# A change to a kernel

A Trainium2 kernel in raw Bass. Each change is traced through the code before it is run; then its result is given, and at the end why.

## The inputs

From the reference program:

~~~python
D_MODEL = 1024
BATCH = 1
SEQ = 512
DEPTH = 1
D_INNER = 2 * D_MODEL
D_ATTN = D_INNER // 2
D_SSM = D_INNER - D_ATTN
SB_HEAD_DIM = 64
SB_HEADS = D_ATTN // SB_HEAD_DIM
SSM_HEAD_DIM = 64
SSM_HEADS = D_SSM // SSM_HEAD_DIM
SSM_GROUPS = 2
SSM_STATE = 128
CONV_WIDTH = 4
SSD_CHUNK = 128
Q_BLOCK = 128
NORM_EPS = 1e-6
D_XBC = D_SSM + 2 * SSM_GROUPS * SSM_STATE
D_PROJ = 4 * D_ATTN + D_XBC + SSM_HEADS + D_SSM
DT_MIN = 1e-3
DT_MAX = 1e-1
DEPTH_2 = 2
N_MIXERS = 2
RWKV_HEAD = 64
RWKV_HEADS = D_MODEL // RWKV_HEAD
DECAY_LORA = 64
AAA_LORA = 64
MV_LORA = 32
GATE_LORA = 160
GN_EPS = 64e-5
N_RWKV_BRANCHES = 6
ATT_HEADS = 16
QK_HEAD = 64
V_HEAD = 64
Q_LORA = 256
KV_LORA = 128
IDX_HEADS = 8
IDX_DIM = 64
TOPK_MAX = 256
DSA_IN = Q_LORA + KV_LORA + IDX_DIM + IDX_HEADS
REL_BUCKETS = 32
REL_MAX_DIST = 128
D_FF = 2816
CONV_W = 3
DN_ALPHA = (2 * DEPTH_2) ** 0.25
DN_BETA = (8 * DEPTH_2) ** -0.25
LN_EPS = 1e-5
_drawn_inputs = setup_inputs
def setup_inputs(seed=0):
    out = dict(first_inputs(seed))
    for name, value in second_inputs(seed + 1).items():
        if name != "x":
            out[name + "_2"] = value
    return out
def setup_inputs(seed=0):
    import zlib
    import numpy as np
    out = dict(_drawn_inputs(seed))
    spreads = {}
    factors = {'conv_b': 6.389,
     'd_skip': 3.56,
     'rwkv_w1_2': 4.648,
     'rwkv_w2_2': 4.692,
     'rwkv_a0_2': 5.624,
     'rwkv_k_k_2': 8.0,
     'rwkv_k_a_2': 4.902,
     'rwkv_lnx_g_2': 8.0,
     'rwkv_lnx_b_2': 8.0,
     'dsa_q_norm_g_2': 8.0,
     'dsa_kv_norm_g_2': 8.0,
     'dsa_kidx_g_2': 8.0,
     'dsa_kidx_b_2': 8.0,
     'ffn_conv_b_2': 6.081}
    for name, (base, spread) in spreads.items():
        noise = np.random.default_rng([zlib.crc32(name.encode()), seed]).standard_normal(out[name].shape)
        drawn = base * np.exp(spread * noise) if base else spread * noise
        out[name] = jnp.asarray(drawn.astype(out[name].dtype))
    for name, factor in factors.items():
        out[name] = (out[name] * factor).astype(out[name].dtype)
    return out
~~~

## The kernel

This version passes the check below. Parts that the changes do not touch are left out, as marked.

~~~python
import numpy as np
import concourse.bass as bass
from concourse import mybir
from contextlib import ExitStack
P = 128
T = 512
D = 1024
KT = D // P
NB = T // P
HD = 64
H = D // HD
D_SSM = 1024
# ... lines 13 to 20 left out
NEG = -1e30
C0 = float(np.exp(-0.5))
BAND = T + P
TAKEN = -3e38
EXP_UP = 1 + 2e-6
SB_W = [T - P * i for i in range(NB)]
SB_AT = [0, 512, 1024, 896]
SB_N = 1280
# ... lines 29 to 42 left out
def square_constants():
# ... lines 44 to 48 left out
    pair = [(p >> (i + 1) == f >> (i + 1)) & (((p >> i) & 1) == 1) & (((f >> i) & 1) == 0) for i in range(6)]
    first_t = (p >> 1 == f >> 1) & ((p & 1) == 0) & ((f & 1) == 1)
    beside = lambda a, b: np.concatenate([np.asarray(a, np.float32), np.asarray(b, np.float32)], axis=1)
    out["lt_le64"] = beside(p < f, p <= f)
    out["first64"] = beside(pair[0], first_t)
    out["ident64"], out["pairs64_0"], out["pairs64_1"], out["pairs64_2"] = (
        beside(p == f, p == f), beside(pair[1], pair[2]), beside(pair[3], pair[4]), beside(pair[5], p == f))
    return np.concatenate([np.asarray(out[m], np.float32) for m in MATS], axis=1)
def late_constant():
    out = np.zeros((P, SB_N), np.float32)
    p, f = np.arange(P)[:, None], np.arange(P)[None, :]
    for i in range(NB):
# ... lines 61 to 67 stand in the diff
    return (np.arange(BUCKETS)[:, None] == b[None, :]).astype(np.float32)
def head_selectors():
    channel, head = np.arange(D)[:, None] // HD, np.arange(H)[None, :]
    one = (channel == head).astype(np.float32)
    return one.reshape(KT, P, H).transpose(1, 0, 2).reshape(P, KT * H), one.T
ORDER = ["xT", "cols", "squares", "late", "bucket1h", "w_ada", "w_q", "w_k", "w_v", "w_in", "w_z", "w_dt", "w_out", "w_rkv", "w_w1", "w_a1",
         "w_g1", "w_w2", "w_a2", "w_g2", "w_o", "d_in", "d_uq", "d_widx", "d_uk", "d_uv", "d_qidx", "d_wo", "rel_bias",
         "up0", "up1", "down0", "down1"]
def program(nc, A, out, stop=None, dump=None):
# ... lines 77 to 85 left out
    def sem(name):
        section.append(nc.alloc_semaphore(name))
        return section[-1]
# ... lines 89 to 92 left out
    with ctx:
        F = [sb(f"act{i}", [P, KT, T]) for i in range(5)]
# ... lines 95 to 97 left out
        small = sb("small", [P, 256])
        mod = sb("mod", [P, 24])
        stat = sb("stat", [P, 2, T])
# ... lines 101 to 117 left out
        PS = ctx.enter_context(nc.psum_tensor("banks", [P, 8, T], f32))
        late = sb("late", [P, SB_N])
        aux = sb("aux", [P, 3584])
        ctx.callback(give_up, 0)
        restore("first")
        def col(name, i):
            return cols[:, COL_AT[name] + i:COL_AT[name] + i + 1]
        def mat(name):
            return squares[:, MAT_AT[name] * P:MAT_AT[name] * P + P]
# ... lines 127 to 129 left out
        def planned(array, n_tiles, k_tiles, n_cols=P):
            for n in n_tiles:
                for k in range(0, k_tiles, 8):
                    w = min(8, k_tiles - k)
                    plan.append((array[n, :, k * n_cols:(k + w) * n_cols], w * n_cols))
# ... lines 135 to 138 left out
        planned(A["w_ada"], range(16, 24), 8)
        planned(A["w_in"], range(20), 8)
        planned(A["w_dt"], range(1), 8, 16)
        planned(A["w_z"], range(8), 8)
        planned(A["w_out"], range(16), 8)
        planned(A["w_rkv"], range(24), 8)
        planned(A["w_w1"], range(1), 8, 64)
        planned(A["w_a1"], range(1), 8, 64)
        planned(A["w_g1"], range(2), 8, 80)
# ... lines 148 to 157 stand in the diff
        weight_loaded = [nc.alloc_semaphore(f"weight_loaded{i}") for i in range(RING)]
        weight_used = nc.alloc_semaphore("weight_used")
        stored = nc.alloc_semaphore("out_stored")
        at = {"issued": 0, "used": 0, "ahead": 0}
        def next_chunk(pe):
            i = at["used"]
            pe.wait_ge(weight_loaded[i % RING], 16 * (i // RING + 1))
            at["used"] += 1
            at["ahead"] = max(0, at["ahead"] - 1)
            return ring[:, i % RING, :]
        def run_stage(*programs):
            with nc.Block() as block:
                @block.tensor
                def _(pe):
                    for p in programs:
                        p["tensor"](pe)
                @block.vector
                def _(dve):
                    for p in programs:
                        p["vector"](dve)
                @block.scalar
                def _(act):
                    for p in programs:
                        p["scalar"](act)
                @block.sync
                def _(sp):
                    stream(sp)
        def gemm_program(name, n_tiles, k_tiles, rhs, evac, n_cols=P, prepare=None, rhs_ready=None):
            per = -(-k_tiles // 8)
            first = at["used"] + at["ahead"]
# ... lines 188 to 223 left out
        def gemm(*args, **kw):
            run_stage(gemm_program(*args, **kw))
        def split_program(name, k_tiles, rhs, evac, prepare=None, rhs_ready=None):
            x_high, x_low, w_high, w_low = open_split(name, 7, 2)
            first = at["used"] + at["ahead"]
# ... lines 229 to 232 left out
            def tensor(pe):
                for k in range(k_tiles):
# ... lines 235 to 238 left out
                    for n in range(8):
                        high, low = (w[:, k % 2, n * P:(n + 1) * P] for w in (w_high, w_low))
# ... lines 241 to 280 left out
        def split_chain(name, *jobs):
            x_high, x_low, w_high, w_low = open_split(name, 7, 2)
            first = at["used"] + at["ahead"]
# ... lines 284 to 289 left out
            def tensor(pe):
                for s, (job, k) in enumerate(steps):
# ... lines 292 to 296 left out
                    for n in range(8):
                        if k == 0 and g:
                            pe.wait_ge(taken, 8 * (g - 1) + n + 1)
                        if job.get("tokens"):
                            left, right = slice(n // 2 * P, (n // 2 + 1) * P), slice(n % 2 * T, (n % 2 + 1) * T)
# ... lines 302 to 304 left out
                        else:
                            high, low = (w[:, s % 2, n * P:(n + 1) * P] for w in (w_high, w_low))
# ... lines 307 to 361 left out
        def stream(sp):
            while at["issued"] < min(len(plan), at["used"] + RING):
                i = at["issued"]
                src, w = plan[i]
                if i >= RING:
                    sp.wait_ge(weight_used, i - RING + 1)
                sp.dma_start(ring[:, i % RING, 0:w], src).then_inc(weight_loaded[i % RING], 16)
                at["issued"] += 1
        def norm_program(name, x, n_tiles, n_channels, eps, gain, write, centered=False, bias=None, scratch=None, turn=0):
            summed, squared, eps_set, fixed = sem(name + "_summed"), sem(name + "_squared"), sem(name + "_eps_set"), sem(name + "_fixed")
            centred, rooted, scaled, shifted = sem(name + "_centred"), sem(name + "_rooted"), sem(name + "_scaled"), sem(name + "_shifted")
# ... lines 373 to 378 left out
                        mm = nc.tensor.matmul(means, mat("ones"), x(i), start=i == 0, stop=i == n_tiles - 1)
# ... lines 380 to 382 left out
                    mm = nc.tensor.matmul(squares_sum, mat("ones"), sq(i), start=i == 0, stop=i == n_tiles - 1)
# ... lines 384 to 420 left out
        def norm(*args, **kw):
            run_stage(norm_program(*args, **kw)[0])
        def loads(name, pairs):
            loaded = sem(name)
            with nc.Block() as block:
                @block.scalar
                def _(act):
                    for dst, src in pairs:
                        act.dma_start(dst, src).then_inc(loaded, 16)
                    act.wait_ge(loaded, 16 * len(pairs))
                @block.sync
                def _(sp):
                    stream(sp)
        def copy_act(dst):
            return lambda eng, n, bank: nc.scalar.copy(dst(n), bank)
        def copy_dve(dst):
            return lambda eng, n, bank: nc.vector.tensor_copy(dst(n), bank)
# ... lines 438 to 444 left out
                    def _(sp):
                        sp.dma_start(dump, ap).then_inc(w, 16)
                        for i in range(RING):
                            sp.wait_ge(weight_loaded[i], 16 * len(range(i, at["issued"], RING)))
                        sp.wait_ge(w, 16)
                raise Stop
        def rows(t):
            return lambda i: t[:, i, :]
# ... lines 453 to 457 left out
        squared, summed, rooted, fixed, eps_set = (sem("norm_in_" + n) for n in ("squared", "summed", "rooted", "fixed", "eps_set"))
        scaled, shifted = sem("norm_in_scaled"), sem("norm_in_shifted")
        root, fix, eps_col, sq = stat[:, 0, :], stat[:, 1, :], small[:, 250:251], F[3]
# ... lines 461 to 470 left out
                mm = nc.tensor.matmul(PS[:, bank, at_col + n:at_col + n + 1], row_of(n), mat("ones")[:, 0:1], start=True, stop=True, skip_group_check=True)
# ... lines 472 to 479 left out
                mm = nc.tensor.matmul(PS[:, 5, :], mat("ones"), sq[:, i, :], start=i == 0, stop=i == KT - 1)
# ... lines 481 to 557 left out
        z_ready, z_copied, size_ready, exped, logged = (sem("sb_" + n) for n in ("z_ready", "z_copied", "size", "exp_done", "log_done"))
# ... lines 559 to 645 left out
                nc.vector.tensor_copy(ident_r, mat("ident")).then_inc(mats_ready, 1)
# ... lines 647 to 704 left out
            def _(sp):
                stream(sp)
        restore("after_sb")
        checkpoint("o", o[:, :, :])
        def conv_program(name, n_tiles, rhs, taps, w_col, b_col, dst, pair_out=None, split=None):
# ... lines 710 to 787 left out
                def _(dve):
                    nc.vector.tensor_tensor(dst, a, b, ALU.mult)
                @block.sync
                def _(sp):
                    stream(sp)
# ... lines 793 to 802 left out
        flat = lambda t: t[:, :, :].rearrange("p a b -> p (a b)")
# ... lines 804 to 809 left out
        first = at["used"]
        with nc.Block() as block:
            @block.tensor
            def _(pe):
                w = next_chunk(pe)
                for b in range(NB):
                    for k in range(8):
                        mm = nc.tensor.matmul(PS[:, 0, b * H:(b + 1) * H], h[:, k, b * P:(b + 1) * P], w[:, k * H:(k + 1) * H], start=k == 0, stop=k == 7)
                mm.then_inc(weight_used, 1)
            @block.scalar
            def _(act):
                nc.scalar.activation(by_block(ea_), over_blocks("a_log"), ACT.Exp).then_inc(dt_act, 1)
                act.wait_ge(dt_step, 2)
                nc.scalar.activation(m_, m_, ACT.Exp).then_inc(dt_act, 1)
                act.wait_ge(dt_act, 2)
                nc.scalar.activation(m_, m_, ACT.Ln, bias=1.0).then_inc(dt_act, 1)
            @block.vector
            def _(dve):
                dve.wait_ge(weight_used, first + 1)
                nc.vector.tensor_tensor(by_block(z_), by_block(PS[:, 0, 0:64]), over_blocks("dt_bias"), ALU.add).then_inc(dt_step, 1)
                dve.wait_ge(dt_step, 1)
                nc.vector.tensor_scalar(m_, z_, 80.0, None, ALU.min).then_inc(dt_step, 1)
                dve.wait_ge(dt_act, 3)
                nc.vector.tensor_tensor(dt_, m_, z_, ALU.max).then_inc(dt_step, 1)
                dve.wait_ge(dt_step, 3)
                nc.vector.scalar_tensor_tensor(out=da_, in0=dt_, scalar=-1.0, in1=ea_, op0=ALU.mult, op1=ALU.mult).then_inc(dt_step, 1)
            @block.sync
            def _(sp):
                stream(sp)
        y = F[5]
        state = sdt[:, 512:1536]
        acum, total, cend, etot = sdt[:, 320:336], sdt[:, 336:352], sdt[:, 352:368], sdt[:, 368:384]
# ... lines 842 to 849 left out
            def _(dve):
                nc.vector.memset(state, 0.0).then_inc(zeroed, 1)
# ... lines 852 to 860 left out
                    nc.tensor.matmul(PS[:, 0, 16:32], mat("ones"), da_c, start=True, stop=True).then_inc(cums, 1)
                    for i in range(8):
                        mm = nc.tensor.transpose(PS[:, 1 + i // 4, i % 4 * P:(i % 4 + 1) * P], xs[:, i, t0:t1], mat("ident"))
# ... lines 864 to 866 left out
                        nc.tensor.transpose(PS[:, 3, g * P:(g + 1) * P], bc[:, g, t0:t1], mat("ident"))
# ... lines 868 to 963 left out
                def _(dve):
                    nc.vector.tensor_tensor(dst[:, :, 1:T], x[:, :, 0:T - 1], x[:, :, 1:T], ALU.subtract)
                    nc.vector.tensor_scalar(dst[:, :, 0:1], x[:, :, 0:1], -1.0, None, ALU.mult)
                @block.sync
                def _(sp):
                    stream(sp)
# ... lines 970 to 976 left out
                def _(pe):
                    for n in range(8):
                        if n >= 4:
                            pe.wait_ge(taken, n - 3)
                        for j, (w, hid) in enumerate(parts):
                            mm = nc.tensor.matmul(PS[:, n % 4, :], w[:, n * P:(n + 1) * P], hid, start=j == 0, stop=j == len(parts) - 1)
                        mm.then_inc(ready, 1)
# ... lines 984 to 989 left out
                    def _(act):
                        run(act)
                else:
                    @block.vector
                    def _(dve):
                        run(dve)
# ... lines 996 to 1047 left out
        key_sums, rooted, inverted, spread, key_unit = sem("key_sums"), sem("key_rooted"), sem("key_inverted"), sem("key_spread"), sem("key_unit")
        restarted, summed, centred, gain_less, k_scaled = sem("restarted"), sem("log_summed"), sem("log_centred"), sem("gain_less"), sem("k_scaled")
# ... lines 1050 to 1167 left out
            def _(dve):
                nc.vector.memset(S_, 0.0).then_inc(s_zero, 1)
# ... lines 1170 to 1180 left out
        with nc.Block() as block:
# ... lines 1182 to 1306 left out
            def _(dve):
                def take_gram(i, n, x):
# ... lines 1309 to 1317 left out
                    bank, dst = (2 * x, with_b[c % 4]) if n in (1, 3) else (2 * x, with_k[c % 4])
# ... lines 1319 to 1403 left out
        with nc.Block() as block:
# ... lines 1405 to 1465 left out
            def _(pool):
                for n in range(8):
                    nc.gpsimd.tensor_scalar(bonus[:, n, :], bonus[:, n, :], col("lnx_b", n), None, ALU.add).then_inc(bonus_shifted, 1)
                for n in range(8):
                    pool.wait_ge(bonus_shifted, n + 1)
                    pool.wait_ge(gn_scaled, n + 1)
                    nc.gpsimd.tensor_tensor(yy[:, n, :], yy[:, n, :], bonus[:, n, :], ALU.add).then_inc(gn_shifted, 1)
            @block.scalar
            def _(act):
                for dst, src, landed in ((of_heads, A["of_heads"], heads_in), (to_heads, A["to_heads"], heads_in),
                                         (g2_[0], A["w_g2"][0:80, :], g2_in), (g2_[1], A["w_g2"][80:160, :], g2_in)):
                    act.dma_start(dst, src).then_inc(landed, 16)
                for n in range(8):
                    act.wait_ge(gn_centred, n + 1)
                    nc.scalar.activation(sq[:, n, :], yy[:, n, :], ACT.Square, scale=HD ** -0.5).then_inc(gn_squared, 1)
                act.wait_ge(weight_used, first_g + 2)
# ... lines 1482 to 1485 left out
                nc.scalar.activation(sums16, PS[0:H, 0, :], ACT.Sqrt, bias=small[0:H, 250:251]).then_inc(gn_rooted, 1)
                for n in range(8):
                    act.wait_ge(gate_out, n + 1)
                    nc.scalar.copy(gate[:, n, :], PS[:, 3 + n % 4, :]).then_inc(gate_moved, 1)
            @block.sync
            def _(sp):
                stream(sp)
        def add_to_x(e, n, b):
            return nc.vector.scalar_tensor_tensor(out=x[:, n, :], in0=x[:, n, :], scalar=ALPHA, in1=b, op0=ALU.mult, op1=ALU.add)
        def layer_norm(layer, which):
            i0 = (2 * layer + which) * 8
            return norm_program(f"ln{layer}{which}", rows(x), 8, D, 1e-5, lambda i: col("ln_g", i0 + i), rows(x), centered=True,
                 bias=lambda i: col("ln_b", i0 + i), scratch=rows(F[3]))
        def ffn(layer):
            hid = lambda i: F[1 + i // 8][:, i % 8, :]
            tile_of = lambda n: n // 2 + n % 2 * FT
            ln, ln_ready = layer_norm(layer, 0)
            parts = open_split(f"up{layer}", 5, KT)
            run_stage(ln, conv_program(f"up{layer}", 2 * FT, None, 3,
                      lambda n, j: col("ffn_conv_w", (layer * 3 + j) * 2 * FT + tile_of(n)),
                      lambda n: col("ffn_conv_b", layer * 2 * FT + tile_of(n)),
                      lambda n: F[4][:, n // 2 % 2, :] if n % 2 else hid(n // 2), pair_out=hid, split=(*parts, rows(x), ln_ready)))
            split_gemm(f"down{layer}", FT, hid, {"dve": add_to_x})
# ... lines 1509 to 1593 stand in the diff
                        act.wait_ge(sc_made, 8 * (b - 1) + i + 1)
# ... lines 1595 to 1602 stand in the diff
                        dve.wait_ge(sc_relu, 8 * (b - 1) + i + 1)
                        wcol = w_idx[:, b * 8 + i:b * 8 + i + 1]
                        if i == 0:
                            nc.vector.tensor_scalar(left(b)[:, 0:n], rel[i][:, 0:n], wcol, None, ALU.mult).then_inc(sc_added, 1)
                        else:
                            dve.wait_ge(sc_added, 9 * (b - 1) + i)
                            nc.vector.scalar_tensor_tensor(out=left(b)[:, 0:n], in0=rel[i][:, 0:n], scalar=wcol, in1=left(b)[:, 0:n],
                                                           op0=ALU.mult, op1=ALU.add).then_inc(sc_added, 1)
                    dve.wait_ge(sc_added, 9 * (b - 1) + 8)
                    nc.vector.tensor_tensor(left(b)[:, b * P:n], left(b)[:, b * P:n], mat("neg_after"), ALU.add).then_inc(sc_added, 1)
                dve.wait_ge(sc_added, 27)
                for k in range(TOPK // 8):
                    for b in range(1, NB):
                        if k:
                            dve.wait_ge(select, 6 * k - 3 + b)
                        nc.vector.max(out=best[:, 8 * b:8 * b + 8], in_=left(b)[:, 0:(b + 1) * P]).then_inc(select, 1)
                    for b in range(1, NB):
                        dve.wait_ge(select, 6 * k + b)
                        nc.vector.match_replace(out=left(b)[:, 0:(b + 1) * P], in_to_replace=best[:, 8 * b:8 * b + 8],
                                                in_values=left(b)[:, 0:(b + 1) * P], imm_value=TAKEN).then_inc(select, 1)
# ... lines 1623 to 1665 stand in the diff
                        pe.wait_ge(pt_moved, hh)
# ... lines 1667 to 1712 stand in the diff
                    nc.vector.tensor_scalar(nmx[:, 4 * p:4 * p + 4], mx[:, 4 * p:4 * p + 4], -1.0, None, ALU.mult).then_inc(negated, 1)
                    dve.wait_ge(exped, 4 * hh + 4)
                    nc.vector.reciprocal(rs[:, 4 * p:4 * p + 4], sm[:, 4 * p:4 * p + 4]).then_inc(inverted, 1)
                    dve.wait_ge(inverted, hh + 1)
# ... lines 1717 to 1756 stand in the diff
        checkpoint("x5", ALL(x))
        with nc.Block() as block:
            @block.sync
            def _(sp):
                sp.dma_start(out, ALL(x)).then_inc(stored, 16)
                sp.wait_ge(stored, 16)
def weight_tiles(w, n_cols=P):
    k, n = w.shape
# ... lines 1765 to 1769 left out
def lay_out(i):
    row = lambda v: np.broadcast_to(v.reshape(1, -1), (P, v.size))
    c = {"c": columns(i["c"]), "b_ada": columns(i["b_ada"]), "norm_in_gain": columns(i["norm_in_gain"]),
# ... lines 1773 to 1779 left out
         "kv_norm_g": columns(i["dsa_kv_norm_g_2"]), "kidx_g": columns(np.tile(i["dsa_kidx_g_2"][0], 2)),
         "kidx_b": columns(np.tile(i["dsa_kidx_b_2"][0], 2)),
         "ffn_conv_w": columns(i["ffn_conv_w_2"]), "ffn_conv_b": columns(i["ffn_conv_b_2"])}
    w_in = i["w_in"][0]
    d_in = i["dsa_w_in_2"][0]
# ... lines 1785 to 1796 left out
         "d_in": weight_tiles(np.concatenate([d_in[:, :384], d_in[:, 384:448], d_in[:, 384:448]], axis=1)),
         "d_widx": weight_tiles(d_in[:, 448:456], 8),
         "d_uq": weight_tiles(i["dsa_w_uq_2"][0]), "d_uk": i["dsa_w_uk_2"][0].reshape(H // 2, P, P).transpose(1, 0, 2).reshape(P, -1),
         "d_uv": i["dsa_w_uv_2"][0].transpose(1, 0, 2).reshape(P, -1), "d_qidx": weight_tiles(i["dsa_w_qidx_2"][0]),
# ... lines 1801 to 1817 left out
~~~

## The check

Each version is built for the chip and then run in the instruction-level simulator with its race detector on. The run must end, and the outputs must be finite and agree with the reference within bounds. A version can fail by a data race, a semaphore race, a deadlock, NaN or inf, wrong values, a read of memory that it has not written, or a refusal by the build. The simulator fills memory that was never written with NaN and refuses most reads of bytes that still belong to an earlier tile. The race detector takes semaphore waits and drains, with what follows from them, as order. Queue order serves between TensorE's matmuls and transposes, except in the row-tile case below; on another engine it does not order a compute instruction's write after an earlier compute instruction's read, whatever the distance. It also counts as data races, when nothing orders them, two engines on one PSUM bank and 32-partition quadrant, reads included; two matmuls from different row tiles of one tiling mode into one bank and quadrant; and two Pool instructions in which different Q7 cores both read or both write the same 16 partitions, the cores being counted from each operand's start partition. A wait on an engine's compute instruction covers its earlier compute instructions. Most reads of SBUF or PSUM bytes last written under another tensor's name are refused, padding included.

## Change 1, to the kernel above

~~~diff
--- before.py
+++ after.py
@@ -61,7 +61,7 @@
         out[:, SB_AT[i]:SB_AT[i] + P] = np.where(p >= f, NEG, 0)
     return out
 def bucket_constant():
-    n = np.maximum(T - 1 - np.arange(BAND), 0)
+    n = np.maximum(np.arange(BAND) - (P - 1), 0)
     nf = np.maximum(n, 1).astype(np.float32)
     large = 16 + (np.log(nf / 16) / np.log(128 / 16) * 16).astype(np.int32)
     b = np.where(n < 16, n, np.minimum(large, BUCKETS - 1))
@@ -148,10 +148,11 @@
         planned(A["w_o"], range(8), 8)
         planned(A["up0"], [i + j * FT for i in range(FT) for j in range(2)], 8)
         planned(A["down0"], range(FT), 8)
-        planned(A["d_in"], range(4), 8)
+        planned(A["d_in"], [0, 1, 3], 8)
         planned(A["d_widx"], range(1), 8, 8)
+        planned(A["d_qidx"], range(4), 2)
+        planned(A["d_in"], [2], 8)
         planned(A["d_uq"], range(8), 2)
-        planned(A["d_qidx"], range(4), 2)
         planned(A["d_wo"], range(8), 8)
         planned(A["up1"], [i + j * FT for i in range(FT) for j in range(2)], 8)
         planned(A["down1"], range(FT), 8)
@@ -1509,85 +1510,129 @@
         split_gemm("w_o", 8, rows(yy), {"dve": add_to_x})
         ffn(0)
         end_section()
-        low = F[1]
-        c_q, c_kv, k_idx = rows(low), low[:, 2, :], low[:, 3, :]
+        low, qd, qi, mask = F[1], F[2], F[3], F[4]
+        left = lambda b: F[4][:, 4 + b, :]
+        rel = [F[5][:, i, :] for i in range(8)]
+        toep = [F[6], F[7]]
+        f8 = flat(F[8])
+        uv, uk = f8[:, 0:1024], f8[:, 1024:2048]
+        f8_tile = lambda i: f8[:, 2048 + i * T:2048 + (i + 1) * T]
+        qabs = [low[:, 4 + i, :] for i in range(4)] + [qd[:, i, :] for i in range(4)] + [f8_tile(i) for i in range(4)] + [qd[:, 4 + i, :] for i in range(4)]
+        sq_q, root_q, fix_q, sq_k, root_k, fix_k = [qd[:, i, :] for i in range(2)], qd[:, 2, :], qd[:, 3, :], qd[:, 4, :], qd[:, 5, :], qd[:, 6, :]
+        var_kv, root_kv, fix_kv, sq_kv = (f8_tile(i) for i in range(4))
+        ckv, k_idx, ckv_rev, ckv_tok = low[:, 2, :], low[:, 3, :], stat[:, 0, :], aux[:, 0:T]
+        oneh, rb, band = aux[0:32, 512:512 + BAND], aux[0:32, 512 + BAND:528 + BAND], aux[0:16, 1280:1280 + BAND]
+        w_idx, best = small[:, 144:176], small[:, 176:208]
+        eps_q, eps_k = small[:, 251:252], small[:, 252:253]
+        band_dram = nc.dram_tensor("band", (H, BAND), f32, kind="Internal")
         ln, ln_ready = layer_norm(0, 1)
-        run_stage(ln, gemm_program("d_in", 4, 8, rows(x), {"act": copy_act(rows(low))}, rhs_ready=ln_ready))
-        w_idx = small[:, 144:176]
-        w_idx_taken = sem("w_idx_taken")
+        rel_bias_in, latent_w_in, band_made, band_taken, band_stored, toep_loaded = (
+            sem(n) for n in ("rel_bias_in", "latent_w_in", "band_made", "band_taken", "band_stored", "toeplitz_loaded"))
+        eps_made, d_in_taken, q_squared, q_summed, q_rooted, q_fixed, q_scaled = (
+            sem(n) for n in ("dsa_eps", "d_in_taken", "q_squared", "q_summed", "q_rooted", "q_fixed", "q_scaled"))
+        k_mean, k_centred, k_squared, k_summed, k_rooted, k_fixed, k_scaled, k_shifted = (
+            sem("kidx_" + n) for n in ("mean", "centred", "squared", "summed", "rooted", "fixed", "scaled", "shifted"))
+        w_idx_taken, qi_taken, qd_taken, sc_made, sc_relu, sc_added, select = (
+            sem(n) for n in ("w_idx_taken", "q_idx_taken", "q_taken", "index_scores_made", "index_relu", "index_added", "selected"))
+        kv_copied, kv_squared, kv_summed, kv_rooted, kv_fixed, kv_turned = (
+            sem("ckv_" + n) for n in ("copied", "squared", "summed", "rooted", "fixed", "reversed"))
+        tok_made, tok_taken, qa_made, qa_moved = sem("ckv_tok_made"), sem("ckv_tok_taken"), sem("absorbed"), sem("absorbed_moved")
         first = at["used"]
+        QI_BANK = [1, 2, 3, 6]
         with nc.Block() as block:
             @block.tensor
             def _(pe):
+                def project(bank, ready=None):
+                    w = next_chunk(pe)
+                    for k in range(8):
+                        if ready:
+                            ready(pe, k)
+                        mm = nc.tensor.matmul(PS[:, bank, :], w[:, k * P:(k + 1) * P], x[:, k, :], start=k == 0, stop=k == 7)
+                    mm.then_inc(weight_used, 1)
+                ln["tensor"](pe)
+                pe.wait_ge(rel_bias_in, 32)
+                nc.tensor.matmul(PS[0:16, 6, :], rb, oneh[:, 0:T], start=True, stop=True)
+                nc.tensor.matmul(PS[0:16, 7, 0:P], rb, oneh[:, T:BAND], start=True, stop=True).then_inc(band_made, 1)
+                project(0, ln_ready)
+                project(1)
+                project(2)
+                pe.wait_ge(band_taken, 1)
+                for i in range(2):
+                    pe.wait_ge(q_squared, i + 1)
+                    mm = nc.tensor.matmul(PS[:, 6, :], mat("ones"), sq_q[i], start=i == 0, stop=i == 1)
+                mm.then_inc(q_summed, 1)
+                pe.wait_ge(d_in_taken, 3)
+                nc.tensor.matmul(PS[:, 7, :], mat("ones"), k_idx, start=True, stop=True).then_inc(k_mean, 1)
                 w = next_chunk(pe)
                 for b in range(NB):
                     for k in range(8):
                         mm = nc.tensor.matmul(PS[:, 0, b * 8:(b + 1) * 8], x[:, k, b * P:(b + 1) * P], w[:, k * 8:(k + 1) * 8], start=k == 0, stop=k == 7)
                 mm.then_inc(weight_used, 1)
-            @block.vector
-            def _(dve):
-                dve.wait_ge(weight_used, first + 1)
-                nc.vector.tensor_scalar(w_idx, PS[:, 0, 0:32], 8 ** -0.5 * 64 ** -0.5, None, ALU.mult).then_inc(w_idx_taken, 1)
-            @block.sync
-            def _(sp):
-                stream(sp)
-        norm("norm_cq", c_q, 2, 256, 1e-6, lambda i: col("q_norm_g", i), c_q, scratch=rows(F[8]))
-        norm("norm_ckv", lambda i: c_kv, 1, P, 1e-6, lambda i: col("kv_norm_g", 0), lambda i: c_kv, scratch=rows(F[8]))
-        norm("norm_kidx", lambda i: k_idx, 1, P, 1e-5, lambda i: col("kidx_g", 0), lambda i: k_idx, centered=True,
-             bias=lambda i: col("kidx_b", 0), scratch=rows(F[8]))
-        qd, qi = F[2], F[3]
-        gemm("d_uq", 8, 2, c_q, {"act": lambda e, n, b: nc.scalar.mul(qd[:, n, :], b, HD ** -0.5)})
-        gemm("d_qidx", 4, 2, c_q, {"dve": copy_dve(rows(qi))})
-        f8 = flat(F[8])
-        uk, uv = f8[:, 0:1024], f8[:, 1024:2048]
-        qabs = [f8[:, 2048 + i * T:2048 + (i + 1) * T] for i in range(2)]
-        lg = [flat(F[3])[:, 1280 + i * SB_N:1280 + (i + 1) * SB_N] for i in range(2)]
-        rb, oneh, band = flat(F[5])[0:32, 0:16], flat(F[5])[0:32, 512:512 + BAND], flat(F[5])[0:16, 2048:2048 + BAND]
-        loads("dsa_loaded", [(rb, A["rel_bias"]), (oneh, A["bucket1h"]), (uk, A["d_uk"]), (uv, A["d_uv"])])
-        band_dram = nc.dram_tensor("band", (H, BAND), f32, kind="Internal")
-        toep = [F[6], F[7]]
-        band_made, band_taken, band_stored, toep_loaded = sem("band_made"), sem("band_taken"), sem("band_stored"), sem("toeplitz_loaded")
-        ckv_tok = aux[:, 0:T]
-        tok_made, tok_taken = sem("ckv_tok_made"), sem("ckv_tok_taken")
-        with nc.Block() as block:
-            @block.tensor
-            def _(pe):
-                nc.tensor.matmul(PS[0:16, 0, :], rb, oneh[:, 0:T], start=True, stop=True)
-                nc.tensor.matmul(PS[0:16, 1, 0:P], rb, oneh[:, T:BAND], start=True, stop=True).then_inc(band_made, 1)
-                for b in range(NB):
-                    mm = nc.tensor.transpose(PS[:, 2, b * P:(b + 1) * P], low[:, 2, b * P:(b + 1) * P], mat("ident"))
-                mm.then_inc(tok_made, 1)
-            @block.scalar
-            def _(act):
-                act.wait_ge(band_made, 1)
-                nc.scalar.copy(band, PS[0:16, 0:2, :].rearrange("p a b -> p (a b)")[:, 0:BAND]).then_inc(band_taken, 1)
-                act.wait_ge(tok_made, 1)
-                nc.scalar.copy(ckv_tok, PS[:, 2, :]).then_inc(tok_taken, 1)
-            @block.sync
-            def _(sp):
-                sp.wait_ge(band_taken, 1)
-                sp.dma_start(band_dram.ap(), band).then_inc(band_stored, 16)
-                sp.wait_ge(band_stored, 16)
-                for i in range(2):
-                    src = bass.AP(band_dram, i * 8 * BAND, [[1, P], [BAND, 8], [1, T]])
-                    sp.dma_start(toep[i][:, :, :], src).then_inc(toep_loaded, 16)
-                stream(sp)
-        mask, left = F[4], lambda b: F[4][:, 4 + b, :]
-        best = small[:, 176:208]
-        rel = [F[5][:, i, :] for i in range(8)]
-        sc_made, sc_relu, sc_added, select = sem("index_scores_made"), sem("index_relu"), sem("index_added"), sem("selected")
-        with nc.Block() as block:
-            @block.tensor
-            def _(pe):
+                pe.wait_ge(k_squared, 1)
+                nc.tensor.matmul(PS[:, 4, :], mat("ones"), sq_k, start=True, stop=True).then_inc(k_summed, 1)
+                for i in range(4):
+                    w = next_chunk(pe)
+                    for k in range(2):
+                        if i == 0:
+                            pe.wait_ge(q_scaled, k + 1)
+                        mm = nc.tensor.matmul(PS[:, QI_BANK[i], :], w[:, k * P:(k + 1) * P], low[:, k, :], start=k == 0, stop=k == 1)
+                    mm.then_inc(weight_used, 1)
+                pe.wait_ge(w_idx_taken, 1)
+                pe.wait_ge(k_shifted, 1)
+                pe.wait_ge(qi_taken, 4)
                 for b in range(1, NB):
                     n = (b + 1) * P
                     for i in range(8):
                         half_p = slice(i % 2 * HD, (i % 2 + 1) * HD)
                         if b > 1:
                             pe.wait_ge(sc_relu, 8 * (b - 2) + i + 1)
-                        nc.tensor.matmul(PS[:, i, 0:n], qi[half_p, i // 2, b * P:(b + 1) * P], low[half_p, 3, 0:n], start=True, stop=True).then_inc(sc_made, 1)
+                        nc.tensor.matmul(PS[:, i, 0:n], qi[half_p, i // 2, b * P:(b + 1) * P], k_idx[half_p, 0:n], start=True, stop=True).then_inc(sc_made, 1)
+                pe.wait_ge(sc_relu, 17)
+                project(0)
+                for n in range(8):
+                    w = next_chunk(pe)
+                    if n < 6:
+                        pe.wait_ge(sc_relu, 16 + n + 3)
+                    else:
+                        pe.wait_ge(qd_taken, n - 5)
+                    for k in range(2):
+                        mm = nc.tensor.matmul(PS[:, 2 + n % 6, :], w[:, k * P:(k + 1) * P], low[:, k, :], start=k == 0, stop=k == 1)
+                    mm.then_inc(weight_used, 1)
+                pe.wait_ge(kv_squared, 1)
+                nc.tensor.matmul(PS[:, 1, :], mat("ones"), sq_kv, start=True, stop=True).then_inc(kv_summed, 1)
+                pe.wait_ge(qd_taken, 8)
+                pe.wait_ge(latent_w_in, 32)
+                for i in range(8):
+                    if i >= 3:
+                        pe.wait_ge(qa_moved, 2 * i - 4)
+                    for j in range(2):
+                        half_p = slice(j * HD, (j + 1) * HD)
+                        nc.tensor.matmul(PS[:, 2 + 2 * (i % 3) + j, :], uk[half_p, i * P:(i + 1) * P], qd[half_p, i, :], start=True, stop=True).then_inc(qa_made, 1)
+                pe.wait_ge(kv_turned, 1)
+                for b in range(NB):
+                    mm = nc.tensor.transpose(PS[:, 0, b * P:(b + 1) * P], ckv_rev[:, T - (b + 1) * P:T - b * P], mat("ident"))
+                mm.then_inc(tok_made, 1)
             @block.scalar
             def _(act):
+                ln["scalar"](act)
+                act.wait_ge(band_made, 1)
+                nc.scalar.copy(band, PS[0:16, 6:8, :].rearrange("p a b -> p (a b)")[:, 0:BAND]).then_inc(band_taken, 1)
+                for i in range(2):
+                    act.wait_ge(d_in_taken, i + 1)
+                    nc.scalar.activation(sq_q[i], low[:, i, :], ACT.Square, scale=256 ** -0.5).then_inc(q_squared, 1)
+                act.wait_ge(eps_made, 2)
+                act.wait_ge(q_summed, 1)
+                nc.scalar.activation(root_q, PS[:, 6, :], ACT.Abs_reciprocal_sqrt, bias=eps_q).then_inc(q_rooted, 1)
+                act.wait_ge(k_centred, 1)
+                nc.scalar.activation(sq_k, k_idx, ACT.Square, scale=P ** -0.5).then_inc(k_squared, 1)
+                act.wait_ge(k_summed, 1)
+                nc.scalar.activation(root_k, PS[:, 4, :], ACT.Abs_reciprocal_sqrt, bias=eps_k).then_inc(k_rooted, 1)
+                for i in range(4):
+                    if i == 1:
+                        act.wait_ge(k_scaled, 1)
+                        nc.scalar.activation(k_idx, k_idx, ACT.Identity, bias=col("kidx_b", 0)).then_inc(k_shifted, 1)
+                    act.wait_ge(weight_used, first + 5 + i)
+                    nc.scalar.copy(qi[:, i, :], PS[:, QI_BANK[i], :]).then_inc(qi_taken, 1)
                 for b in range(1, NB):
                     n = (b + 1) * P
                     for i in range(8):
@@ -1595,8 +1640,51 @@
                         if b > 1:
                             act.wait_ge(sc_added, 9 * (b - 2) + i + 1)
                         nc.scalar.activation(rel[i][:, 0:n], PS[:, i, 0:n], ACT.Relu).then_inc(sc_relu, 1)
+                act.wait_ge(weight_used, first + 9)
+                nc.scalar.activation(sq_kv, PS[:, 0, :], ACT.Square, scale=P ** -0.5).then_inc(kv_squared, 1)
+                nc.scalar.copy(ckv, PS[:, 0, :]).then_inc(kv_copied, 1)
+                for n in range(8):
+                    act.wait_ge(weight_used, first + 10 + n)
+                    nc.scalar.mul(qd[:, n, :], PS[:, 2 + n % 6, :], HD ** -0.5).then_inc(qd_taken, 1)
+                act.wait_ge(kv_summed, 1)
+                nc.scalar.activation(root_kv, PS[:, 1, :], ACT.Abs_reciprocal_sqrt, bias=eps_q).then_inc(kv_rooted, 1)
+                nc.scalar.activation(var_kv, PS[:, 1, :], ACT.Identity, bias=eps_q).then_inc(kv_rooted, 1)
+                for i in range(8):
+                    if i == 4:
+                        act.wait_ge(kv_fixed, 5)
+                        nc.scalar.mul(ckv_rev[:, ::-1], ckv, col("kv_norm_g", 0)).then_inc(kv_turned, 1)
+                    act.wait_ge(qa_made, 2 * i + 2)
+                    for j in range(2):
+                        nc.scalar.copy(qabs[2 * i + j], PS[:, 2 + 2 * (i % 3) + j, :]).then_inc(qa_moved, 1)
+                act.wait_ge(tok_made, 1)
+                nc.scalar.copy(ckv_tok, PS[:, 0, :]).then_inc(tok_taken, 1)
             @block.vector
             def _(dve):
+                nc.vector.memset(eps_q, 1e-6).then_inc(eps_made, 1)
+                nc.vector.memset(eps_k, 1e-5).then_inc(eps_made, 1)
+                ln["vector"](dve)
+                def inverse_root(total, eps, root, fix, rooted, fixed):
+                    dve.wait_ge(rooted, 1)
+                    nc.vector.scalar_tensor_tensor(out=fix, in0=total, scalar=eps, in1=root, op0=ALU.add, op1=ALU.mult).then_inc(fixed, 1)
+                    dve.wait_ge(fixed, 1)
+                    nc.vector.scalar_tensor_tensor(out=fix, in0=fix, scalar=-0.5, in1=root, op0=ALU.mult, op1=ALU.mult).then_inc(fixed, 1)
+                    dve.wait_ge(fixed, 2)
+                    nc.vector.scalar_tensor_tensor(out=root, in0=fix, scalar=1.5, in1=root, op0=ALU.add, op1=ALU.mult).then_inc(fixed, 1)
+                    dve.wait_ge(fixed, 3)
+                for n, dst in enumerate((low[:, 0, :], low[:, 1, :], k_idx)):
+                    dve.wait_ge(weight_used, first + n + 1)
+                    nc.vector.tensor_copy(dst, PS[:, n, :]).then_inc(d_in_taken, 1)
+                dve.wait_ge(k_mean, 1)
+                nc.vector.scalar_tensor_tensor(out=k_idx, in0=PS[:, 7, :], scalar=-1.0 / P, in1=k_idx, op0=ALU.mult, op1=ALU.add).then_inc(k_centred, 1)
+                inverse_root(PS[:, 6, :], eps_q, root_q, fix_q, q_rooted, q_fixed)
+                for i in range(2):
+                    nc.vector.scalar_tensor_tensor(out=low[:, i, :], in0=low[:, i, :], scalar=col("q_norm_g", i), in1=root_q,
+                                                   op0=ALU.mult, op1=ALU.mult).then_inc(q_scaled, 1)
+                dve.wait_ge(weight_used, first + 4)
+                nc.vector.tensor_scalar(w_idx, PS[:, 0, 0:32], 8 ** -0.5 * 64 ** -0.5, None, ALU.mult).then_inc(w_idx_taken, 1)
+                inverse_root(PS[:, 4, :], eps_k, root_k, fix_k, k_rooted, k_fixed)
+                nc.vector.scalar_tensor_tensor(out=k_idx, in0=k_idx, scalar=col("kidx_g", 0), in1=root_k, op0=ALU.mult, op1=ALU.mult).then_inc(k_scaled, 1)
+                dve.wait_ge(w_idx_taken, 1)
                 for b in range(1, NB):
                     n = (b + 1) * P
                     for i in range(8):
@@ -1623,43 +1711,58 @@
                 dve.wait_ge(select, 6 * (TOPK // 8))
                 for b in range(1, NB):
                     n = (b + 1) * P
-                    nc.vector.tensor_scalar(mask[:, b, 0:n], left(b)[:, 0:n], TAKEN / 2, NEG, ALU.is_ge, ALU.mult).then_inc(select, 1)
-                nc.vector.tensor_copy(mask[:, 0, 0:P], mat("neg_after")).then_inc(select, 1)
+                    nc.vector.tensor_scalar(mask[:, b, 0:n][:, ::-1], left(b)[:, 0:n], TAKEN / 2, NEG, ALU.is_ge, ALU.mult).then_inc(select, 1)
+                nc.vector.tensor_copy(mask[:, 0, 0:P][:, ::-1], mat("neg_after")).then_inc(select, 1)
+            @block.gpsimd
+            def _(pool):
+                pool.wait_ge(kv_rooted, 2)
+                nc.gpsimd.tensor_tensor(fix_kv, var_kv, root_kv, ALU.mult).then_inc(kv_fixed, 1)
+                pool.wait_ge(kv_fixed, 1)
+                nc.gpsimd.tensor_tensor(fix_kv, fix_kv, root_kv, ALU.mult).then_inc(kv_fixed, 1)
+                pool.wait_ge(kv_fixed, 2)
+                nc.gpsimd.tensor_scalar(fix_kv, fix_kv, -0.5, 1.5, ALU.mult, ALU.add).then_inc(kv_fixed, 1)
+                pool.wait_ge(kv_fixed, 3)
+                nc.gpsimd.tensor_tensor(root_kv, fix_kv, root_kv, ALU.mult).then_inc(kv_fixed, 1)
+                pool.wait_ge(kv_fixed, 4)
+                pool.wait_ge(kv_copied, 1)
+                nc.gpsimd.tensor_tensor(ckv, ckv, root_kv, ALU.mult).then_inc(kv_fixed, 1)
             @block.sync
             def _(sp):
+                for dst, src, landed in ((rb, A["rel_bias"], rel_bias_in), (oneh, A["bucket1h"], rel_bias_in),
+                                         (uk, A["d_uk"], latent_w_in), (uv, A["d_uv"], latent_w_in)):
+                    sp.dma_start(dst, src).then_inc(landed, 16)
+                sp.wait_ge(band_taken, 1)
+                sp.dma_start(band_dram.ap(), band).then_inc(band_stored, 16)
+                sp.wait_ge(band_stored, 16)
+                for i in range(2):
+                    src = bass.AP(band_dram, i * 8 * BAND, [[1, P], [BAND, 8], [1, T]])
+                    sp.dma_start(toep[i][:, :, :], src).then_inc(toep_loaded, 16)
+                stream(sp)
                 sp.wait_ge(toep_loaded, 32)
         LG_BANK = [(2, 0), (3, 0), (2, P), (4, 0)]
         L_AT = [0, P, 3 * P, 6 * P]
+        TURN_OF = [0, 2, 1, 3]
         att = F[5]
-        pt_ = aux[:, T:T + SB_N]
-        olat = aux[:, 1792:2304]
-        mx, sm = small[:, 208:216], small[:, 216:224]
-        nmx, rs = small[:, 224:232], small[:, 232:240]
-        names = ["qabs_made", "qabs_moved", "logits_made", "masked", "negated", "exped", "inverted", "scaled", "turned",
+        lg = [flat(F[3])[:, SB_N:2 * SB_N], flat(F[3])[:, 2 * SB_N:3 * SB_N], flat(F[4])[:, 2048:2048 + SB_N]]
+        biased = [late[:, 0:SB_N], aux[:, 2304:3584]]
+        pt_ = [aux[:, T:T + SB_N], flat(F[3])[:, 0:SB_N]]
+        olat = [aux[:, 1792:2304], f8[:, 1024:1536]]
+        mx, sm = small[:, 176:192], small[:, 192:208]
+        nmx, rs = small[:, 208:224], small[:, 224:240]
+        names = ["biased", "logits_made", "masked", "negated", "exped", "inverted", "scaled", "turned",
                  "turned_moved", "olat_made", "olat_moved", "o_made", "o_moved"]
-        (qa_made, qa_moved, lg_made, lg_masked, negated, exped, inverted, scaled, pt_made, pt_moved, ol_made, ol_moved,
+        (bias_made, lg_made, lg_masked, negated, exped, inverted, scaled, pt_made, pt_moved, ol_made, ol_moved,
          oo_made, oo_moved) = (sem("dsa_" + n) for n in names)
         with nc.Block() as block:
             @block.tensor
             def _(pe):
-                def absorb(hh):
-                    half_p = slice(hh % 2 * HD, (hh % 2 + 1) * HD)
-                    if hh:
-                        pe.wait_ge(qa_moved, hh)
-                    if hh >= 4:
-                        pe.wait_ge(oo_moved, hh - 3)
-                    nc.tensor.matmul(PS[:, 0, :], uk[half_p, hh // 2 * P:(hh // 2 + 1) * P], qd[half_p, hh // 2, :], start=True, stop=True).then_inc(qa_made, 1)
                 def logits(hh):
-                    pe.wait_ge(qa_moved, hh + 1)
                     if hh:
                         pe.wait_ge(lg_masked, 4 * hh)
-                    for b in range(NB):
+                    for b in TURN_OF:
                         n = (b + 1) * P
                         bank, at0 = LG_BANK[b]
-                        dst = PS[:, bank, at0:at0 + n]
-                        nc.tensor.matmul(dst, qabs[hh % 2][:, b * P:(b + 1) * P], low[:, 2, 0:n], start=True, stop=False)
-                        mm = nc.tensor.matmul(dst, mat("flip"), toep[hh // 8][:, hh % 8, T - n:T], start=False, stop=True)
-                    mm.then_inc(lg_made, 1)
+                        nc.tensor.matmul(PS[:, bank, at0:at0 + n], qabs[hh][:, b * P:(b + 1) * P], ckv_rev[:, T - n:T], start=True, stop=True).then_inc(lg_made, 1)
                 def turn(hh):
                     pe.wait_ge(scaled, 4 * hh + 4)
                     if hh:
@@ -1667,46 +1770,47 @@
                     for i in range(NB):
                         for b in range(i, NB):
                             at0 = SB_AT[i] + (b - i) * P
-                            mm = nc.tensor.transpose(PS[:, 5 + at0 // T, at0 % T:at0 % T + P], lg[hh % 2][:, L_AT[b] + i * P:L_AT[b] + (i + 1) * P], mat("ident"))
+                            mm = nc.tensor.transpose(PS[:, 5 + at0 // T, at0 % T:at0 % T + P], lg[hh % 3][:, L_AT[b] + (b - i) * P:L_AT[b] + (b - i + 1) * P], mat("ident"))
                     mm.then_inc(pt_made, 1)
                 def latent(hh):
                     pe.wait_ge(pt_moved, hh + 1)
                     if hh:
                         pe.wait_ge(ol_moved, hh)
                     for i in range(NB):
-                        mm = nc.tensor.matmul(PS[:, 1, i * P:T], ckv_tok[:, i * P:(i + 1) * P], pt_[:, SB_AT[i]:SB_AT[i] + SB_W[i]],
+                        mm = nc.tensor.matmul(PS[:, 1, i * P:T], ckv_tok[:, i * P:(i + 1) * P], pt_[hh % 2][:, SB_AT[i]:SB_AT[i] + SB_W[i]],
                                               start=i == 0, stop=i == NB - 1)
                     mm.then_inc(ol_made, 1)
-                def values(hh):
-                    pe.wait_ge(ol_moved, hh + 1)
-                    pe.wait_ge(qa_moved, min(hh + 4, H))
-                    half_p = slice(hh % 2 * HD, (hh % 2 + 1) * HD)
-                    nc.tensor.matmul(PS[half_p, 0, :], uv[:, hh * HD:(hh + 1) * HD], olat, start=True, stop=True).then_inc(oo_made, 1)
-                absorb(0)
-                absorb(1)
+                def values(pair):
+                    pe.wait_ge(ol_moved, 2 * pair + 2)
+                    if pair:
+                        pe.wait_ge(oo_moved, pair)
+                    for j in range(2):
+                        hh = 2 * pair + j
+                        nc.tensor.matmul(PS[j * HD:(j + 1) * HD, 0, :], uv[:, hh * HD:(hh + 1) * HD], olat[j], start=True, stop=True, skip_group_check=True).then_inc(oo_made, 1)
                 logits(0)
+                logits(1)
                 for hh in range(H + 1):
                     if hh + 2 < H:
-                        absorb(hh + 2)
-                    if hh + 1 < H:
-                        logits(hh + 1)
+                        logits(hh + 2)
                     if hh < H:
                         turn(hh)
+                    if hh >= 3 and hh % 2:
+                        values((hh - 3) // 2)
                     if hh:
-                        values(hh - 1)
-                    if hh < H:
-                        latent(hh)
+                        latent(hh - 1)
+                values(H // 2 - 1)
             @block.vector
             def _(dve):
                 for hh in range(H):
-                    p = hh % 2
-                    dve.wait_ge(lg_made, hh + 1)
-                    if hh >= 2:
-                        dve.wait_ge(pt_made, hh - 1)
-                    for b in range(NB):
+                    p = hh % 3
+                    if hh >= 3:
+                        dve.wait_ge(pt_made, hh - 2)
+                    for i, b in enumerate(TURN_OF):
                         n = (b + 1) * P
                         bank, at0 = LG_BANK[b]
-                        nc.vector.tensor_tensor_reduce(out=lg[p][:, L_AT[b]:L_AT[b] + n], in0=PS[:, bank, at0:at0 + n], in1=mask[:, b, 0:n],
+                        dve.wait_ge(bias_made, 4 * hh + i + 1)
+                        dve.wait_ge(lg_made, 4 * hh + max(i, 1) + 1)
+                        nc.vector.tensor_tensor_reduce(out=lg[p][:, L_AT[b]:L_AT[b] + n], in0=PS[:, bank, at0:at0 + n], in1=biased[hh % 2][:, L_AT[b]:L_AT[b] + n],
                                                        scale=1.0, scalar=-3e38, op0=ALU.add, op1=ALU.max,
                                                        accum_out=mx[:, 4 * p + b:4 * p + b + 1]).then_inc(lg_masked, 1)
                     dve.wait_ge(lg_masked, 4 * hh + 4)
@@ -1717,40 +1821,47 @@
                     for b in range(NB):
                         part = lg[p][:, L_AT[b]:L_AT[b] + (b + 1) * P]
                         nc.vector.tensor_scalar(part, part, rs[:, 4 * p + b:4 * p + b + 1], None, ALU.mult).then_inc(scaled, 1)
+            @block.gpsimd
+            def _(pool):
+                for hh in range(H):
+                    if hh >= 2:
+                        pool.wait_ge(lg_masked, 4 * (hh - 1))
+                    for b in TURN_OF:
+                        n = (b + 1) * P
+                        nc.gpsimd.tensor_tensor(biased[hh % 2][:, L_AT[b]:L_AT[b] + n], toep[hh // 8][:, hh % 8, 0:n], mask[:, b, 0:n], ALU.add).then_inc(bias_made, 1)
             @block.scalar
             def _(act):
-                def absorbed(hh):
-                    act.wait_ge(qa_made, hh + 1)
-                    if hh >= 2:
-                        act.wait_ge(lg_made, hh - 1)
-                    nc.scalar.copy(qabs[hh % 2], PS[:, 0, :]).then_inc(qa_moved, 1)
                 def exps(hh):
-                    p = hh % 2
+                    p = hh % 3
                     act.wait_ge(negated, hh + 1)
                     for b in range(NB):
                         part = lg[p][:, L_AT[b]:L_AT[b] + (b + 1) * P]
                         nc.scalar.activation(part, part, ACT.Exp, bias=nmx[:, 4 * p + b:4 * p + b + 1],
                                              accum_out=sm[:, 4 * p + b:4 * p + b + 1]).then_inc(exped, 1)
-                absorbed(0)
-                absorbed(1)
+                def gather(pair):
+                    act.wait_ge(oo_made, 2 * pair + 2)
+                    nc.scalar.copy(att[:, pair, :], PS[:, 0, :]).then_inc(oo_moved, 1)
                 exps(0)
+                exps(1)
                 for hh in range(H + 1):
-                    if hh + 2 < H:
-                        absorbed(hh + 2)
                     if hh < H:
                         act.wait_ge(pt_made, hh + 1)
-                        if hh:
-                            act.wait_ge(ol_made, hh)
-                        nc.scalar.copy(pt_, PS[:, 5:8, :].rearrange("p a b -> p (a b)")[:, 0:SB_N]).then_inc(pt_moved, 1)
+                        if hh >= 2:
+                            act.wait_ge(ol_made, hh - 1)
+                        nc.scalar.copy(pt_[hh % 2], PS[:, 5:8, :].rearrange("p a b -> p (a b)")[:, 0:SB_N]).then_inc(pt_moved, 1)
+                    if hh >= 3 and hh % 2:
+                        gather((hh - 3) // 2)
+                    if hh + 2 < H:
+                        exps(hh + 2)
                     if hh:
-                        act.wait_ge(oo_made, hh)
-                        half_p = slice((hh - 1) % 2 * HD, ((hh - 1) % 2 + 1) * HD)
-                        nc.scalar.copy(att[half_p, (hh - 1) // 2, :], PS[half_p, 0, :]).then_inc(oo_moved, 1)
-                    if hh + 1 < H:
-                        exps(hh + 1)
-                    if hh < H:
-                        act.wait_ge(ol_made, hh + 1)
-                        nc.scalar.copy(olat, PS[:, 1, :]).then_inc(ol_moved, 1)
+                        act.wait_ge(ol_made, hh)
+                        if hh >= 3:
+                            act.wait_ge(oo_made, 2 * ((hh - 1) // 2))
+                        nc.scalar.copy(olat[(hh - 1) % 2], PS[:, 1, :]).then_inc(ol_moved, 1)
+                gather(H // 2 - 1)
+            @block.sync
+            def _(sp):
+                stream(sp)
         split_gemm("d_wo", 8, rows(att), {"dve": add_to_x})
         ffn(1)
         run_stage(layer_norm(1, 1)[0])
~~~

### Trace

1. Hunks in order.
- `bucket_constant`: distance becomes `arange(BAND) - 127`.
- The plan: `d_in` becomes tiles 0, 1, 3, then `d_widx`, `d_qidx`, `d_in` tile 2, `d_uq`.
- First block: layer norm, band, latent projections, three norms, index scores, selection, absorption and token transposes share one block. It touches F[1] to F[8], `stat`, `aux`, `small`, all banks and about 38 semaphores, and adds Pool work.
- Mask writes are reversed along keys.
- Attention block: reversed logits without the flip matmul; Pool adds bias to mask in `biased`; `lg` has three slots, `pt_` and `olat` two; `values` goes by pairs.

2. Does the reversal agree everywhere? `toep[p, f] = band[p + f]`, so its distance is p+f-127. Block b has n=(b+1)*128, its query is n-128+p, and the key at f is n-1-f; the distance is again p+f-127. `ckv_rev[:, T-n:T]` at f holds key n-1-f, and the mask is written through `[:, ::-1]`. In `turn`, slice (b-i)*P+q is key i*P+127-q. The token transpose of `ckv_rev[:, T-(b+1)*P:...]` puts key b*P+127-q on row q. All four agree.

3. Does chunk order match the plan? PE takes `project` three times, one `d_widx`, four `d_qidx`, `project(0)` for tile 2, then eight `d_uq`: 17 chunks in plan order. Waits use `first + n + 1` for 1..3, `first + 4`, `first + 5 + i`, `first + 9`, `first + 10 + n`. The counts fit. SP streams late, after `band_stored`, but the band matmuls precede every `project`, so no cycle arises.

4. Early banks. Band writes banks 6 and 7; `q_summed` in 6 follows `band_taken`, as does `k_mean` in 7. `d_widx` in bank 0 follows `d_in_taken` 3. Query-index banks 1, 2, 3, 6 follow `q_scaled`, which comes after both readers of bank 6. Bank 4 is read by ACT, then by VectorE behind `k_rooted`. Which banks the layer norm uses is in left-out lines; no printed line puts it in 6 or 7.

5. Do the norms stall or race? VectorE: three copies, centring after `k_mean`, q root, q scaling, `w_idx`, k root. ACT: band, two squares, q root, k square, k root, then qi copies. PE issues `q_summed`, `k_mean`, `d_widx`, `k_summed`, qi. Each wait points at something issued earlier on the other queues; ACT reaches `k_scaled` at i=1 after it has supplied `k_rooted`. `eps_q` reaches VectorE through `q_rooted`, which sits behind `eps_made` 2. The in-place steps wait `fixed` 1, 2, 3. Each root is one Newton step.

6. Scores to projections: are banks released? Scores start behind `w_idx_taken`, `k_shifted` and `qi_taken` 4, which clears banks 0 to 7. `project(0)` waits `sc_relu` 17, the last relu of bank 0. For n=0, bank 2 waits 19, the relu of i=2; for n=5, bank 7 waits 24. For n=6 and 7, `qd_taken` 1 and 2 cover banks 2 and 3. Bank 1 for `kv_summed` was released at 18, below the 19 already awaited.

7. Can `qabs` destroy an input still needed? i=2 writes qd tiles 0 and 1 after `qa_made` 6, past the matmuls for i=0, 1. i=3 writes tiles 2 and 3 after `qa_made` 8, including the read of tile 3. i=4 and 5 write the f8 scratch tiles after `kv_fixed` 5 and `kv_summed`. i=7 writes tiles 6 and 7 after `qa_made` 16. Matmul i=3 waits `qa_moved` 2, freeing banks 2 and 3. Row half j always meets bank parity j, so the two row tiles never share a bank. qd scratch from the q and k norms is finished by then through `q_scaled` and `k_scaled`.

8. Pool: `kv_rooted` 2 and `kv_copied` precede its reads, each dependent step waits the previous count, and all operands are SBUF tiles from partition 0. It never touches PSUM, which the Trainium skill's PSUM page forbids to it. Bank 0 for the token transpose follows `kv_turned`, after ACT's reads.

9. Who writes the moved buffers? `rb` (1152:1168), `oneh` (512:1152) and `band` (1280:1920) in `aux` are disjoint and behind `rel_bias_in` 32. `uk` and `uv` sit behind `latent_w_in` 32, the full count the DMA page requires. `toep` is awaited by SP before the next block. `olat[1]` overlays `uk` only after absorption; `lg[2]` overlays `left(1)` and `left(2)` after selection; `biased[0]` is written whole over the `late` slice before being read. Sizes hold: `lg[1]` ends at 3840 of 4096, and `biased[1]` ends at 3584.

10. Does bank 2 collide in the logits? PE goes 0, 2, 1, 3; blocks 0 and 2 share bank 2. VectorE waits `4*hh + max(i, 1) + 1`: 2, 2, 3, 4 for hh=0, so it never reads bank 2 while block 2 is being written. The next head waits `lg_masked` 4*hh. `biased` reuse waits 4*(hh-1), exactly the reads of hh-2, and Pool issues in the same order VectorE waits.

11. Slot reuse. `lg` at hh=3 waits `pt_made` 1, turn(0); the same chain orders VectorE's own reuse of `mx` and `rs`, since turn(0) awaited `scaled` 4. ACT's `sm` write waits `negated` hh+1, which covers the older reciprocal. `pt_` at hh=2 waits `ol_made` 1; `olat` at hh=3 waits `oo_made` 2.

12. Deadlock by hand. hh=0: logits(2), turn(0); ACT moves, then exps(2). hh=3: logits(5), turn(3), values(0) on `ol_moved` 2 given at ACT hh=2, latent(2); gather(0) finds `oo_made` 2. hh=15: values(6) needs `ol_moved` 14, given at ACT hh=14. hh=16: latent(15), then values(7) on `ol_moved` 16; ACT awaits `oo_made` 14, copies, then gathers at 16. It drains. The two value matmuls write different partition halves of bank 0, with no second row tile.

13. Weighing: no fault followed. The riskiest new access is the reuse of qd by `qabs`, closed by `act.wait_ge(qa_made, 2 * i + 2)`. Residual doubt rests on the unprinted layer-norm banks and on the builder's handling of the reversed slices and the pointer operand of `nc.scalar.mul`. The forecast is a pass.

Verdict before the run: it passes the check (chance of passing: 77 in 100).

### Result

The version passed the check. It also gave the right result on a Trainium2 chip.

## Why change 1 passed

A near version failed with a data race:

~~~text
PsumBankConflict: PSUM bank conflict (core 0): DVE READ(banks) and the earlier PE WRITE(banks) both use PSUM bank 2, partitions 0-31, and nothing orders them: the earlier instruction is PE instruction #8982 and engine DVE is only synchronized with PE instructions through #8980.
Prior Instruction I-15380 :  PE Matmult out=[dt.float32@banks_set+1152:[[4096, 128], [1, 384]]] in=[dt.float32@stat_set+128:[[1024, 128], [1, 384]], dt.float32@act1_set+2304:[[4096, 128], [1, 128]]] start_tensor_calc=True stop_tensor_calc=True tile_size=(128, 128) tile_position=(0, 0)  update:S[dsa_logits_made]++1
[cut]
~~~

From that version to this one:

~~~diff
--- before.py
+++ after.py
@@ -1742,4 +1742,5 @@
         LG_BANK = [(2, 0), (3, 0), (2, P), (4, 0)]
         L_AT = [0, P, 3 * P, 6 * P]
+        TURN_OF = [0, 2, 1, 3]
         att = F[5]
         lg = [flat(F[3])[:, SB_N:2 * SB_N], flat(F[3])[:, 2 * SB_N:3 * SB_N], flat(F[4])[:, 2048:2048 + SB_N]]
@@ -1759,5 +1760,5 @@
                     if hh:
                         pe.wait_ge(lg_masked, 4 * hh)
-                    for b in range(NB):
+                    for b in TURN_OF:
                         n = (b + 1) * P
                         bank, at0 = LG_BANK[b]
@@ -1805,9 +1806,9 @@
                     if hh >= 3:
                         dve.wait_ge(pt_made, hh - 2)
-                    for b in range(NB):
+                    for i, b in enumerate(TURN_OF):
                         n = (b + 1) * P
                         bank, at0 = LG_BANK[b]
-                        dve.wait_ge(bias_made, 4 * hh + b + 1)
-                        dve.wait_ge(lg_made, 4 * hh + b + 1)
+                        dve.wait_ge(bias_made, 4 * hh + i + 1)
+                        dve.wait_ge(lg_made, 4 * hh + max(i, 1) + 1)
                         nc.vector.tensor_tensor_reduce(out=lg[p][:, L_AT[b]:L_AT[b] + n], in0=PS[:, bank, at0:at0 + n], in1=biased[hh % 2][:, L_AT[b]:L_AT[b] + n],
                                                        scale=1.0, scalar=-3e38, op0=ALU.add, op1=ALU.max,
@@ -1826,5 +1827,5 @@
                     if hh >= 2:
                         pool.wait_ge(lg_masked, 4 * (hh - 1))
-                    for b in range(NB):
+                    for b in TURN_OF:
                         n = (b + 1) * P
                         nc.gpsimd.tensor_tensor(biased[hh % 2][:, L_AT[b]:L_AT[b] + n], toep[hh // 8][:, hh % 8, 0:n], mask[:, b, 0:n], ALU.add).then_inc(bias_made, 1)
~~~

The place most likely to break is PSUM bank 2 in the attention block. `LG_BANK = [(2, 0), (3, 0), (2, P), (4, 0)]` puts blocks 0 and 2 in that bank, and each logits matmul now increments `lg_made` by itself, so VectorE can start a head before all four are done.

In the near version both engines ran 0, 1, 2, 3, and VectorE read block 0 after `lg_made` reached 4*hh+1, while PE could still be writing block 2. The message shows this: the PE write at `banks_set+1152`, 384 wide, is bank 2 (1024) plus P, so block 2. The DVE read is likely block 0's; VectorE "is only synchronized with PE instructions through #8980", two before #8982.

Here `TURN_OF = [0, 2, 1, 3]` issues both bank-2 matmuls first, and `dve.wait_ge(lg_made, 4 * hh + max(i, 1) + 1)` makes the first read wait for two. Later matmuls go to banks 3 and 4. The next head's writes wait for `lg_masked` at 4*hh. Pool uses the same order, so `bias_made` 4*hh+i+1 names the right block.

The deciding rule, one bank and quadrant for two engines at once, is in the PSUM page and the message. The chip run gave the right result.

The trace in hindsight. Step 10 decided it: waits 2, 2, 3, 4 for the first head, with blocks 0 and 2 complete before any read of bank 2.

Step 7 holds at "after `qa_made` 6, past the matmuls for i=0, 1". The count 6 covers i=0, 1 and 2, two increments each, so the reads of qd tiles 0 and 1 are done.

Step 7 also holds at "i=4 and 5 write the f8 scratch tiles after `kv_fixed` 5 and `kv_summed`": `qabs` 8 to 11 are those tiles, written by i=4 and 5; at i=4 ACT waits for `kv_fixed` 5, and it awaited `kv_summed` earlier on the same queue.

Step 4 left the layer norm's banks to left-out lines. The pass settles that doubt, the reversed slices and the `nc.scalar.mul` operand.

To carry over. When a per-head semaphore increment becomes one per block, check which blocks share a PSUM bank, and that the first read waits for every write to that bank that does not itself wait for the read, with producer and consumer orders matching.
